# A change to a kernel

A Trainium2 kernel in raw Bass. Each change is traced through the code before it is run; then its result is given, and at the end why.

## The inputs

From the reference program:

~~~python
D_MODEL = 1024
BATCH = 1
SEQ = 1024
DEPTH = 1
DEC_BATCH = 1
DEC_SEQ = 256
PAST_LEN = 128
HEAD_DIM = 64
N_HEADS = 8
N_KV_HEADS = 2
GQ = N_HEADS // N_KV_HEADS
Q_DIM = N_HEADS * HEAD_DIM
KV_DIM = N_KV_HEADS * HEAD_DIM
WINDOW = 128
BLK = 128
N_BUCKETS = 32
MAX_DISTANCE = 128
D_INNER = 1024
SSD_HEAD_DIM = 64
N_SSD_HEADS = D_INNER // SSD_HEAD_DIM
N_SSD_GROUPS = 2
HPG = N_SSD_HEADS // N_SSD_GROUPS
D_STATE = 64
CHUNK = 128
CONV_WIDTH = 5
CONV_PAD = CONV_WIDTH // 2
BC_DIM = N_SSD_GROUPS * D_STATE
CONV_DIM = D_INNER + 2 * BC_DIM
N_EGROUPS = 4
EXPERTS_PER_GROUP = 4
N_EXPERTS = N_EGROUPS * EXPERTS_PER_GROUP
TOP_K_INNER = 2
D_EXPERT = 256
PLE_DIM = 256
EPS = 1e-6
SPLIT_SIZES = [Q_DIM, KV_DIM, KV_DIM, D_INNER, CONV_DIM, N_SSD_HEADS, N_SSD_HEADS, D_MODEL, D_MODEL]
IN_COLS = int(sum(SPLIT_SIZES))
SPLITS = [int(s) for s in np.cumsum(SPLIT_SIZES)[:-1]]
kernel_name = "hybrid_swa_ssd_hmoe_encoder"
~~~

The reference program's inputs, by name, type and shape:

~~~text
x_prompt: float32 [1, 1024, 1024]
x_sample: float32 [1, 256, 1024]
p_prompt: float32 [1, 1, 1024, 256]
p_sample: float32 [1, 1, 256, 256]
g_mix: float32 [1, 1024]
w_in: float32 [1, 1024, 5152]
rel_bias: float32 [32, 8]
attn_sink: float32 [1, 8]
w_attn_out: float32 [1, 512, 1024]
conv_w: float32 [1, 5, 1280]
conv_b: float32 [1, 1280]
a_log_f: float32 [1, 16]
a_log_b: float32 [1, 16]
dt_bias_f: float32 [1, 16]
dt_bias_b: float32 [1, 16]
d_skip: float32 [1, 16]
ssd_norm_g: float32 [1, 1024]
w_ssd_out: float32 [1, 1024, 1024]
w_out: float32 [1, 1024, 1024]
g_ffn: float32 [1, 1024]
router_g: float32 [1, 1024, 4]
router_g_b: float32 [1, 4]
router_e: float32 [1, 1024, 16]
router_e_b: float32 [1, 16]
w_gate_up: float32 [1, 16, 1024, 512]
w_down: float32 [1, 16, 256, 1024]
g_ple: float32 [1, 1024]
w_ple_gate: float32 [1, 1024, 1024]
w_ple_proj: float32 [1, 256, 1024]
g_final: float32 [1024]
~~~

## The kernel

This version passes the check below. Parts that the changes do not touch are left out, as marked.

~~~python
from contextlib import ExitStack
import numpy as np
import concourse.bass as bass
from concourse import mybir
F32 = mybir.dt.float32
F32R = mybir.dt.float32r
I32 = mybir.dt.int32
U32 = mybir.dt.uint32
ALU = mybir.AluOpType
ACT = mybir.ActivationFunctionType
AX = mybir.AxisListType
ds = bass.ds
P = 128
D = 1024
SEQS = (1024, 256)
T = sum(SEQS)
NT = T // P
# ... lines 18 to 38 left out
N_EXP = 16
# ... lines 40 to 52 left out
C_ID, C_REV, C_INCU, C_INCL, C_GT, C_LT, C_ONE = (P * n for n in range(7))
# ... lines 54 to 117 left out
def warm_up(pe, k, bank, count):
    ident = k.const[:, C_ID:C_ID + P]
    for _ in range(count):
        pe.matmul(bank.rearrange("p (a n) -> p a n", a=4), ident, ident.unsqueeze(1).to_broadcast([P, 4, P]),
# ... lines 122 to 152 left out
class TileNorm:
    def __init__(self, k, tag, gain, o_gain, o_stats):
# ... lines 155 to 158 left out
        self.g_in, self.half_set, self.squared, self.scaled, self.rstd, self.normed = k.sems(
            None, *(f"{tag}_{n}" for n in ("g_in", "half_set", "squared", "scaled", "rstd", "normed")))
    def load(self, sp):
        sp.dma_start(self.gb[:, :], self.gain.partition_broadcast(P)).then_inc(self.g_in, 16)
    def square(self, act, t, x, junk):
        act.activation(junk, x, ACT.Square, accum_out=self.st[:, t, 0:1]).then_inc(self.squared, 1)
# ... lines 165 to 167 left out
    def root(self, pool, t):
        pool.wait_ge(self.scaled, t + 1)
        pool.tensor_tensor(self.st[:, t, 2:3], self.st[:, t, 1:2], self.nh[:, :], ALU.pow).then_inc(self.rstd, 1)
    def scale(self, dve, t):
        dve.wait_ge(self.squared, t + 1)
        dve.tensor_scalar(self.st[:, t, 1:2], self.st[:, t, 0:1], 1.0 / D, EPS, ALU.mult, ALU.add).then_inc(self.scaled, 1)
    def apply(self, dve, t, x, out):
        if t == 0:
            dve.wait_ge(self.g_in, 16)
        dve.wait_ge(self.rstd, t + 1)
# ... lines 178 to 187 left out
def stage_project_conv(k, hi, lo):
    nc, d = k.nc, k.d
    with ExitStack() as ctx:
# ... lines 191 to 199 left out
        w_hi, w_lo, mm_done, padded, conv_step, conv_read, silu_done, turned, tok_copied = k.sems(
# ... lines 201 to 205 left out
        ident = k.const[:, C_ID:C_ID + P]
# ... lines 207 to 232 left out
        def _(act):
# ... lines 234 to 244 left out
            def silu(c, s):
                act.wait_ge(conv_read, c + 3)
                act.wait_ge(turned, 3 * c + 1)
# ... lines 248 to 272 left out
        def _(pe):
# ... lines 274 to 279 left out
            def turn(c, s):
                pe.wait_ge(silu_done, c + 3)
                for n, (a, m) in enumerate(GROUPS):
                    pe.wait_ge(tok_copied, 3 * c + n + 1)
                    for j in range(m):
                        mm = pe.transpose(tb[(s + n) % 2][:, j, :], xc[:, s, (a + j) * P:(a + j + 1) * P], ident)
                    mm.then_inc(turned, 1)
            pe.sem_inc(mm_done, 2)
            pe.sem_inc(turned, 6)
# ... lines 289 to 299 left out
        def _(dve):
# ... lines 301 to 315 left out
            def tokens(c, s, i):
                dve.wait_ge(stored[s], 16 * (i + 1))
                for n, (a, m) in enumerate(GROUPS):
                    dve.wait_ge(turned, 3 * c + n + 7)
# ... lines 320 to 346 left out
class Decays:
# ... lines 348 to 357 left out
    def vector(self, dve):
# ... lines 359 to 386 left out
        for n in range(2):
            dve.tensor_tensor(q.cf[:, n, :, :], q.dt[:, :, n * 16:(n + 1) * 16], q.e0[:, n, :, :], ALU.mult)
            for g in range(2):
                rows = slice(g * 64, (g + 1) * 64)
# ... lines 391 to 564 left out
def pe_token_tile(pe, out, hi, lo, t, w, c, ktiles=KT):
    for kk in range(ktiles):
        n, half = c * (ktiles // 2) + kk // 2, slice((kk % 2) * 512, (kk % 2) * 512 + 512)
# ... lines 568 to 571 left out
        mm = pe.matmul(out, lo[:, kk, :], w.hi[n][:, half], start=False, stop=(kk == ktiles - 1))
    return mm
def stage_norm_project_z(k, hi, lo):
    nc, d = k.nc, k.d
    with ExitStack() as ctx:
# ... lines 577 to 592 left out
        tile_done, silued, wd_in, wd_h, wd_l, dt_done, dt_copied, dt_turned, turned, hi_s, lo_s = k.sems(
            ctx, "z_tile", "z_silu", "wd_in", "wd_h", "wd_l", "dt_done", "dt_copied", "dt_turned", "z_turned", "z_hi", "z_lo")
        ident = k.const[:, C_ID:C_ID + P]
# ... lines 596 to 617 left out
        def _(act):
            def square(t):
                act.wait_ge(x_in[t % 2], 16 * (t // 2 + 1))
                if t >= 2:
                    act.wait_ge(norm.squared, t - 1)
                norm.square(act, t, xin[t % 2][:, :], junk[t % 2][:, :])
            def split(t):
                act.wait_ge(turned, t + 1)
# ... lines 626 to 658 left out
        def _(pe):
            def turn(t):
# ... lines 661 to 663 left out
                for c in range(KT):
                    mm = pe.transpose(tp[:, c, :], xn[t % 2][:, c * P:(c + 1) * P], ident)
                mm.then_inc(turned, 1)
# ... lines 667 to 686 left out
        def _(dve):
            def normed(t):
                norm.scale(dve, t)
                if t >= 2:
                    dve.wait_ge(turned, t - 1)
# ... lines 692 to 708 left out
def stage_attention(k, att_hi, att_lo):
    nc, d = k.nc, k.d
    with ExitStack() as ctx:
# ... lines 712 to 728 left out
        names = ("v_in", "v_zero", "v_turned", "v_copied", "sink_in", "sink_neg", "score_done", "scored", "step",
                 "probs", "turned", "pt_ready", "pv_done", "att_done", "att_turned", "att_hi_s",
                 "att_lo_s", "ready", "pv_step")
        (v_in, v_zero, v_turned, v_copied, sink_in, sink_neg, score_done, scored, step, probs,
         turned, pt_ready, pv_done, att_done, att_turned, att_hi_s, att_lo_s, ready, pv_step) = k.sems(
             ctx, *(f"att_{n}" for n in names))
        ident = k.const[:, C_ID:C_ID + P]
# ... lines 736 to 743 left out
        def first(n):
# ... lines 745 to 766 left out
        def _(pe):
            pe.sem_inc(score_done, 4)
            pe.sem_inc(turned, 8)
# ... lines 770 to 772 left out
            for t in range(NT):
                if t >= 2:
                    pe.wait_ge(v_copied, t - 1)
                pe.transpose(tp[t % 2][:, 0:P], vt[:, t * P:(t + 1) * P], ident).then_inc(v_turned, 1)
# ... lines 777 to 786 left out
            def turn(n, s, g, m):
# ... lines 788 to 790 left out
                for b in range(3):
                    mm = pe.transpose(tp[m % 2][:, b * P:(b + 1) * P], sc[:, g, m, b * P:(b + 1) * P], ident)
                mm.then_inc(turned, 1)
            def weigh(n, s, g, m, seq):
                pe.wait_ge(pt_ready, 4 * (2 * n + g) + m + 3)
                if g == 0 and m == 0:
                    pe.wait_ge(att_done, n + 1)
                hd = (4 * g + m) * HEAD
                for b in range(3):
                    mm = pe.matmul(pv[:, hd:hd + HEAD], pt[:, m % 2, b * P:(b + 1) * P],
                                   vn[:, ds(n + seq + b, 1), g * HEAD:(g + 1) * HEAD].rearrange("p a n -> p (a n)"),
                                   start=(b == 0), stop=(b == 2))
                mm.then_inc(pv_done, 1)
            def values(n, s, g, seq):
                turn(n, s, g, 0)
                for m in range(1, GQ):
                    turn(n, s, g, m)
                    weigh(n, s, g, m - 1, seq)
                weigh(n, s, g, GQ - 1, seq)
            def out(n, s):
                pe.wait_ge(att_done, n + 2)
                pe.wait_ge(att_lo_s, n + 1)
                for m in range(4):
                    mm = pe.transpose(ap_[:, m, :], att[:, s, m * P:(m + 1) * P], ident)
                mm.then_inc(att_turned, 1)
            def body(n, tables, seq, after):
                score(n, 0, 1)
                values(n, 0, 0, seq)
                if not first(n):
# ... lines 820 to 834 left out
        def _(act):
# ... lines 836 to 844 left out
            def copies(n, g):
                for m in range(GQ):
                    act.wait_ge(turned, 4 * (2 * n + g) + m + 9)
# ... lines 848 to 852 left out
            def body(n, tables, seq, after):
                copies(n, 0)
                exps(n, 1)
                if not first(n):
# ... lines 857 to 869 left out
        def _(dve):
# ... lines 871 to 881 left out
            def stats(n, g, table):
                u = 2 * n + g
                dve.wait_ge(score_done, u + 5)
                dve.wait_ge(turned, 4 * u + 4)
# ... lines 886 to 911 left out
            def body(n, tables, seq, after):
                stats(n, 1, tables[0])
                sums(n, 0, 0)
                if not first(n):
# ... lines 916 to 929 left out
def stage_gated(k, tag, hi, lo, ktiles, unit0, gate0, add, out_sbuf=None):
# ... lines 931 to 1040 left out
def stage_ssd_states(k, q):
    nc, d = k.nc, k.d
    sf, sb = q.st
    with ExitStack() as ctx:
        o = O_W
        xb = [k.at(f"sst_x{s}", [P, D + P], F32, o + s * 4608) for s in range(2)]
        xd = [[k.at(f"sst_xd{n}{s}", [P, D], F32, o + 9216 + (2 * n + s) * 4096) for s in range(2)] for n in range(2)]
# ... lines 1048 to 1059 left out
        def scale(eng, n, i, s, done):
# ... lines 1061 to 1063 left out
            eng.tensor_tensor(xd[n][s][:, :].rearrange("p (h e) -> p h e", e=SSD_HEAD),
# ... lines 1065 to 1067 left out
        def _(pe):
            pe.sem_inc(state_mm, 2)
            warm_up(pe, k, pp[0][0][:, :], 4)
            with pe.Fori(0, NT // 2) as i:
                for s in range(2):
# ... lines 1073 to 1076 left out
                    for n in range(2):
                        for g in range(2):
                            mm = pe.matmul(pp[n][s][g * 64:(g + 1) * 64, :], xb[s][:, D + g * 64:D + (g + 1) * 64],
                                           xd[n][s][:, g * 512:(g + 1) * 512], start=True, stop=True)
# ... lines 1081 to 1088 left out
                    act.activation(of_chunk(sf, t + 1), pp[0][s][:, :], ACT.Copy)
                    act.activation(of_chunk(sb, t), pp[1][s][:, :], ACT.Copy).then_inc(saved, 1)
        def carry(eng, n, to, frm, at, done, m, heads=(0, HPG)):
            st, (h0, h1) = q.st[n], heads
            part = tmp[n][:, h0 * SSD_HEAD:h1 * SSD_HEAD]
            def slot(at):
                return of_chunk(st, at)[:, h0 * SSD_HEAD:h1 * SSD_HEAD]
            eng.tensor_tensor(part.rearrange("p (h e) -> p h e", e=SSD_HEAD),
                              slot(frm).rearrange("p (h e) -> p h e", e=SSD_HEAD),
                              per_head(of_chunk(q.et[:, n, :, :], at)[:, h0:h1]), ALU.mult).then_inc(done, 1)
            eng.wait_ge(done, 2 * m + 1)
            eng.tensor_tensor(slot(to), slot(to), part, ALU.add).then_inc(done, 1)
            eng.wait_ge(done, 2 * m + 2)
        near, far = (0, 5), (5, HPG)
        @block.vector
        def _(dve):
            dve.memset(sf[:, 0, :], 0.0)
            def body(i, s, forward):
                scale(dve, 0, i, s, scaled_f)
                if forward:
                    t = 2 * i + s - 2
                    dve.wait_ge(saved, t + 3)
                    carry(dve, 0, t + 1, t, t, chain_f, t - 1)
            for c in range(4):
                body(c // 2, c % 2, c == 3)
            with dve.Fori(2, QB // 2) as i:
                for s in range(2):
                    body(i, s, True)
            body(QB // 2, 0, True)
            body(QB // 2, 1, False)
            dve.wait_ge(saved, NT + 2)
            for m, p in enumerate(range(QB - 2, 0, -1)):
                carry(dve, 1, p, p + 1, p, chain_near, m, near)
            dve.memset(sf[:, QB, :], 0.0)
        @block.gpsimd
        def _(pool):
            pool.memset(sb[:, NT, :], 0.0)
            with pool.Fori(0, NT // 2) as i:
                for s in range(2):
                    scale(pool, 1, i, s, scaled_b)
            pool.wait_ge(saved, NT + 2)
            for m, p in enumerate(range(QB - 2, 0, -1)):
                carry(pool, 1, p, p + 1, p, chain_far, m, far)
            pool.memset(sb[:, QB, :], 0.0)
def stage_ssd_scan(k, q, y_hi, y_lo):
    nc, d = k.nc, k.d
    sf, sb = q.st
    with ExitStack() as ctx:
        at = [O_W]
        def tile(name, shape, dtype=F32):
            size = 4 * int(np.prod(shape[1:]))
            if at[0] < O_SSD and at[0] + size > O_SSD:
                at[0] = O_ST
            x = k.at("scan_" + name, shape, dtype, at[0])
            at[0] += -(-size // 32) * 32
            return x
        xs = tile("x", [P, D])
        zs = tile("z", [P, D])
        hs = [tile(f"h{s}", [P, 2, 512]) for s in range(2)]
        bc = [tile(f"bc{s}", [P, 2, P]) for s in range(2)]
        xw = [tile(f"xw{s}", [P, 2, D]) for s in range(2)]
        xd = tile("xd", [P, D])
        rf = [tile(f"rf{s}", [P, 4, P]) for s in range(2)]
        rb = [tile(f"rb{s}", [P, 4, P]) for s in range(2)]
        mu = [tile(f"mu{s}", [P, 4, P]) for s in range(2)]
        ml = [tile(f"ml{s}", [P, 4, P]) for s in range(2)]
        cbm = tile("cbm", [P, 2, 2, P])
        y = tile("y", [P, D])
        t2 = tile("t2", [P, D])
        gain = k.at("scan_gain", [P, D], F32, O_KEEP)
        dsk = tile("dsk", [P, N_SSD])
        stat = tile("stat", [P, 3, 2])
        nh = tile("nh", [P, 2])
        assert at[0] <= 229368, at[0]
        seg = [ctx.enter_context(nc.psum_tensor(f"scan_seg{s}", [P, 4, P], F32)) for s in range(2)]
        cbp = ctx.enter_context(nc.psum_tensor("scan_cb", [P, 2, P], F32))
        yp = ctx.enter_context(nc.psum_tensor("scan_y", [P, D], F32))
        yo = ctx.enter_context(nc.psum_tensor("scan_yo", [P, 2, 512], F32))
# ... lines 1167 to 1176 stand in the diff
            return x.rearrange("p (h e) -> p h e", e=width)
        def chunks(eng, body):
            body(0, 0, True, False)
            with eng.Fori(0, NT // 2 - 1) as i:
                body(2 * i + 1, 1, False, False)
                body(2 * i + 2, 0, False, False)
            body(NT - 1, 1, False, True)
        def wait_past(eng, sem, count):
            if not (isinstance(count, int) and count < 1):
                eng.wait_ge(sem, count)
        block = ctx.enter_context(nc.Block())
        @block.sync
        def _(sp):
            sp.dma_start(gain[:, :], d["norm_g"].partition_broadcast(P)).then_inc(par_in, 16)
            sp.dma_start(dsk[:, :], d["d_skip"].partition_broadcast(P)).then_inc(par_in, 16)
            def load(t, s):
                wait_past(sp, yo_done, 2 * t - 2)
                wait_past(sp, x_read, 2 * t)
                sp.dma_start(xs[:, :], d["xtok"][ds(t * P, P), 0:D]).then_inc(x_in, 16)
                sp.dma_start(bc[s][:, :, :], d["bc"][:, ds(t * P, P)].rearrange("(m p) t -> p m t", p=P)).then_inc(bh_in[s], 16)
                sp.dma_start(hs[s][:, 0, :], of_chunk(sf, t)).then_inc(bh_in[s], 16)
                sp.dma_start(hs[s][:, 1, :], of_chunk(sb, t + 1)).then_inc(bh_in[s], 16)
            def body(t, s, first, last):
                if not last:
                    load(t + 1, 1 - s)
                wait_past(sp, gated, t)
                sp.dma_start(zs[:, :], d["ztok"][ds(t * P, P), :]).then_inc(z_in, 16)
            load(0, 0)
            chunks(sp, body)
        @block.gpsimd
        def _(pool):
            pool.memset(nh[:, :], -0.5).then_inc(nh_set, 1)
            def spans(t, quad):
                wait_past(pool, seg_done, 4 * t + quad - 1)
                for r, mask, first in ((rf, C_INCU, 0), (rb, C_INCL, 16)):
                    m = k.const[:, mask:mask + P].unsqueeze(1).to_broadcast([P, 4, P])
                    h = of_chunk(q.dta[:, :, first + 4 * quad:first + 4 * quad + 4], t)
                    ins = pool.tensor_tensor(r[quad % 2][:, :, :], m, per_head(h, P), ALU.mult)
# ... lines 1215 to 1229 stand in the diff
                    root(t - 1)
# ... lines 1231 to 1244 stand in the diff
            def sums(t, quad):
                n = 4 * t + quad
                pe.wait_ge(r_ready, n + 1)
                wait_past(pe, exped, n - 1)
                out = seg[quad % 2][:, :, :]
                pe.matmul(out, k.const[:, C_GT:C_GT + P], rf[quad % 2][:, :, :], start=True, stop=False)
                pe.matmul(out, k.const[:, C_LT:C_LT + P], rb[quad % 2][:, :, :], start=False, stop=True).then_inc(seg_done, 1)
            def cb(t, s):
                pe.wait_ge(bh_in[s], 24 * (t - s) + 48)
                wait_past(pe, cb_masked, t)
                for g in range(2):
                    mm = pe.matmul(cbp[:, g, :], bc[s][g * 64:(g + 1) * 64, 0, :], bc[s][g * 64:(g + 1) * 64, 1, :],
                                   start=True, stop=True)
                    if g == 0:
                        mm.then_inc(cb_half, 1)
                        pe.wait_ge(cb_half, t + 1)
                mm.then_inc(cb_done, 1)
# ... lines 1262 to 1281 stand in the diff
                    mm = pe.matmul(yo[:, g, :], bc[s][g * 64:(g + 1) * 64, 1, :], hs[s][g * 64:(g + 1) * 64, n, :],
                                   start=True, stop=True)
                mm.then_inc(yo_done, 1)
            def turn(t, r):
                pe.wait_ge(ydone, t + 1)
                wait_past(pe, lo_done, 2 * t + r)
                for m in range(4):
                    c = 4 * r + m
# ... lines 1290 to 1296 stand in the diff
                sums(t, 3)
                if not last:
                    cb(t + 1, 1 - s)
                apply(t, s, 2)
                if not first:
                    turn(t - 1, 0)
                if not last:
                    sums(t + 1, 0)
                apply(t, s, 3)
                if not first:
                    turn(t - 1, 1)
                carried(t, s, 0)
                if not last:
                    sums(t + 1, 1)
                carried(t, s, 1)
            warm_up(pe, k, yo[:, 0, :], 4)
            cb(0, 0)
            sums(0, 0)
            sums(0, 1)
            chunks(pe, body)
            turn(NT - 1, 0)
            turn(NT - 1, 1)
        @block.scalar
        def _(act):
            def exp(t, quad):
                n = 4 * t + quad
                act.wait_ge(seg_done, n + 1)
                wait_past(act, m_used, n - 1)
                act.activation(mu[quad % 2][:, :, :], seg[quad % 2][:, :, :], ACT.Exp).then_inc(exped, 1)
            def split(t, r):
                act.wait_ge(turned, 2 * t + r + 1)
                act.activation(y_hi[:, 4 * r:4 * r + 4, ds(t * P, P)], tr[:, :, :], ACT.Copy).then_inc(hi_done, 1)
            def squares(t):
                act.wait_ge(gated, t + 1)
                for g in range(2):
                    ins = act.activation(t2[:, g * 512:(g + 1) * 512], y[:, g * 512:(g + 1) * 512], ACT.Square,
                                         accum_out=stat[:, 0, g:g + 1])
                ins.then_inc(squared, 1)
            def body(t, s, first, last):
                exp(t, 1)
                exp(t, 2)
                if not first:
                    squares(t - 1)
                exp(t, 3)
                if not first:
                    split(t - 1, 0)
                if not last:
                    exp(t + 1, 0)
                if not first:
                    split(t - 1, 1)
            exp(0, 0)
            chunks(act, body)
            squares(NT - 1)
            split(NT - 1, 0)
            split(NT - 1, 1)
        @block.vector
        def _(dve):
            dve.wait_ge(par_in, 32)
            def weigh(t, quad):
                n = 4 * t + quad
                dve.wait_ge(exped, n + 1)
                wait_past(dve, m_used, n - 1)
                for out, half in ((ml, 1), (mu, 0)):
                    ins = dve.tensor_tensor(out[quad % 2][:, :, :], mu[quad % 2][:, :, :],
                                            cbm[:, half, quad // 2, :].unsqueeze(1).to_broadcast([P, 4, P]), ALU.mult)
                ins.then_inc(m_ready, 1)
            def rest(t, r):
                dve.wait_ge(hi_done, 2 * t + r + 1)
                dve.tensor_tensor(y_lo[:, 4 * r:4 * r + 4, ds(t * P, P)], tr[:, :, :],
                                  y_hi[:, 4 * r:4 * r + 4, ds(t * P, P)].bitcast(F32), ALU.subtract).then_inc(lo_done, 1)
            def weigh_x(t, s):
                dve.wait_ge(x_in, 16 * (t + 1))
                wait_past(dve, m_used, 4 * t - 4)
                for n in range(2):
                    ins = dve.tensor_tensor(heads(xw[s][:, n, :]), heads(xs[:, :]),
                                            per_head(of_chunk(q.dt[:, :, n * 16:(n + 1) * 16], t)), ALU.mult)
                ins.then_inc(x_dt, 1)
                dve.wait_ge(x_dt, t + 1)
                dve.sem_inc(x_read, 1)
            def mask_cb(t):
                dve.wait_ge(cb_done, t + 1)
                wait_past(dve, m_ready, 4 * t)
                for half, mask in ((0, C_INCU), (1, C_INCL)):
                    ins = dve.tensor_tensor(cbm[:, half, :, :], cbp[:, :, :],
                                            k.const[:, mask:mask + P].unsqueeze(1).to_broadcast([P, 2, P]), ALU.mult)
                ins.then_inc(cb_masked, 1)
            def forward(t):
                dve.wait_ge(yo_done, 2 * t + 1)
                wait_past(dve, turned, 2 * t)
                dve.tensor_tensor(heads(y[:, :]), yo[:, :, :].rearrange("p g (h e) -> p (g h) e", e=SSD_HEAD),
                                  per_head(of_chunk(q.inc_f, t)), ALU.mult).then_inc(yo_read, 1)
            def within(t):
                dve.wait_ge(m_used, 4 * t + 4)
                dve.wait_ge(yo_read, 2 * t + 1)
                dve.tensor_tensor(y[:, :], yp[:, :], y[:, :], ALU.add).then_inc(y_read, 1)
            def backward(t):
                dve.wait_ge(yo_done, 2 * t + 2)
# ... lines 1394 to 1400 stand in the diff
                dve.wait_ge(z_in, 16 * (t + 1))
                dve.tensor_tensor(y[:, :], y[:, :], zs[:, :], ALU.mult).then_inc(gated, 1)
            def norm(t):
                dve.wait_ge(squared, t + 1)
                dve.tensor_scalar(stat[:, 1, :], stat[:, 0, :], 1.0 / 512, EPS, ALU.mult, ALU.add).then_inc(var, 1)
                dve.wait_ge(rstd, t + 1)
                for g in range(2):
                    c = slice(g * 512, (g + 1) * 512)
                    dve.scalar_tensor_tensor(out=y[:, c], in0=y[:, c], scalar=stat[:, 2, g:g + 1], in1=gain[:, c],
# ... lines 1410 to 1424 stand in the diff
                if not first:
                    rest(t - 1, 0)
                if not last:
                    dve.wait_ge(cb_masked, t + 2)
                    weigh(t + 1, 0)
                if not first:
                    rest(t - 1, 1)
                forward(t)
            mask_cb(0)
            weigh_x(0, 0)
# ... lines 1435 to 1442 stand in the diff
            rest(NT - 1, 1)
class Routing:
    def __init__(self, k):
        o = O_KEEP + 3008
        self.logits = k.at("logits", [P, NT, 20], F32, o)
        self.weight = k.at("pair_weight", [P, 2, NT], F32, o + 800)
        self.slot = k.at("pair_slot", [P, 2, NT], I32, o + 896)
        self.expert = k.at("block_expert", [P, NBLK], I32, o + 992)
        self.ids = k.at("token_ids", [P, NT], I32, o + 1152)
def tile_views(k, tag, offset):
    return [k.at(f"{tag}_hi_done", [P, KT, T], F32, offset), k.at(f"{tag}_lo_done", [P, KT, T], F32, offset + KT * T * 4)]
def by_ktile(x):
    return x.rearrange("p (k n) -> p k n", k=KT)
def stage_out_route(k, mixed, hi, lo, x1, r):
    nc, d = k.nc, k.d
    with ExitStack() as ctx:
        w = ResidentUnits(k, "out", U_OUT, [O_ST + 4096 * j for j in range(4)])
        xin = [k.at(f"out_x{s}", [P, D], F32, O_ST + 4096 * (4 + s)) for s in range(2)]
        rw = k.at("nr_rw", [P, KT, 20], F32, O_ST + 6 * 4096)
        rb = k.at("nr_rb", [P, 20], F32, O_ST + 6 * 4096 + 640)
        norm = TileNorm(k, "nr", d["g_ffn"], O_R2 + 10 * 4096, O_ST + 6 * 4096 + 736)
        h2, turned_h2 = tile_views(k, "out", O_R1)
        zp = [ctx.enter_context(nc.psum_tensor(f"out_p{b}", [P, D], F32)) for b in range(2)]
        tp = ctx.enter_context(nc.psum_tensor("nr_tp", [P, KT, P], F32))
        lp = ctx.enter_context(nc.psum_tensor("nr_lg", [P, NT, 20], F32))
        x_in = k.sems(ctx, "out_x_in0", "out_x_in1")
        tile_done, added, m_hi, m_lo, par_in, stored, turned, copied, routed = k.sems(
            ctx, "out_tile", "out_added", "out_m_hi", "out_m_lo", "nr_par_in", "nr_stored", "nr_turned", "nr_copied",
            "nr_routed")
        ident = k.const[:, C_ID:C_ID + P]
        block = ctx.enter_context(nc.Block())
        @block.sync
        def _(sp):
            w.load(sp)
            norm.load(sp)
            sp.dma_start(rw[:, :, :], d["router"]).then_inc(par_in, 16)
            sp.dma_start(rb[:, :], d["router_b"].partition_broadcast(P)).then_inc(par_in, 16)
            sp.dma_start(r.ids[:, :], d["ids"]).then_inc(par_in, 16)
            for t in range(NT):
                if t >= 2:
                    sp.wait_ge(added, t - 1)
                sp.dma_start(xin[t % 2][:, :], d["x"][t * P:(t + 1) * P, :]).then_inc(x_in[t % 2], 16)
                if t >= 2:
                    sp.wait_ge(norm.normed, t - 1)
                    sp.dma_start(by_ktile(d["h2"][(t - 2) * P:(t - 1) * P, :]), of_tile(h2, t - 2)).then_inc(stored, 16)
            for t in (NT - 2, NT - 1):
                sp.wait_ge(norm.normed, t + 1)
                sp.dma_start(by_ktile(d["h2"][t * P:(t + 1) * P, :]), of_tile(h2, t)).then_inc(stored, 16)
            sp.wait_ge(stored, 16 * NT)
        @block.gpsimd
        def _(pool):
            for n in range(1, 8, 2):
                w.split_lo(pool, n)
            norm.ready(pool)
            for t in range(NT):
                norm.root(pool, t)
        @block.scalar
        def _(act):
            for t in range(NT):
                act.activation(of_tile(hi, t), of_tile(mixed, t), ACT.Copy).then_inc(m_hi, 1)
                for n in range(2 * t, min(2 * t + 2, 8)):
                    w.split_hi(act, n)
            for t in range(NT + 1):
                if t < NT:
                    act.wait_ge(added, t + 1)
                    norm.square(act, t, by_ktile(x1[:, t, :]), of_tile(turned_h2, t))
                if t:
                    act.wait_ge(turned, t)
                    act.activation(of_tile(turned_h2, t - 1), tp[:, :, :], ACT.Copy).then_inc(copied, 1)
        @block.tensor
        def _(pe):
            def turn(t):
                pe.wait_ge(norm.normed, t + 1)
                if t:
                    pe.wait_ge(copied, t)
                for c in range(KT):
                    mm = pe.transpose(tp[:, c, :], h2[:, c, t * P:(t + 1) * P], ident)
                mm.then_inc(turned, 1)
# ... lines 1521 to 1561 left out
def stage_route(k, r):
    nc, d = k.nc, k.d
    with ExitStack() as ctx:
# ... lines 1565 to 1577 left out
        nb, upto, first, ones = (tile(n, [P, N_EXP]) for n in ("nb", "upto", "first", "ones"))
# ... lines 1579 to 1595 left out
        p_in, p_turned, hi_s, lo_s, pp_done, pp_copied = k.sems(
            ctx, *(f"pp_{n}" for n in ("p_in", "turned", "hi", "lo", "done", "copied")))
        ident = k.const[:, C_ID:C_ID + P]
# ... lines 1599 to 1612 left out
        def _(dve):
# ... lines 1614 to 1664 left out
            step(dve.tensor_tensor(first[:, :], upto[:, :], nb[:, :], ALU.subtract))
            step(dve.tensor_tensor(off[:, :, :], pp[0][:, 0:160].rearrange("p (t e) -> p t e", t=NT), base[:, 0:NT, :], ALU.add))
            step(dve.scalar_tensor_tensor(out=off[:, :, :], in0=first[:, :].unsqueeze(1).to_broadcast([P, NT, N_EXP]),
# ... lines 1668 to 1695 left out
        def _(pe):
# ... lines 1697 to 1702 left out
            def turn(m):
                if m >= 2:
                    pe.wait_ge(lo_s, m - 1)
                for t in (2 * m, 2 * m + 1):
                    for c in range(kt):
                        mm = pe.transpose(tp[m % 2][:, c, t % 2, :], pin[:, t, c * P:(c + 1) * P], ident)
# ... lines 1709 to 1735 left out
def stage_experts(k, r):
    nc, d = k.nc, k.d
    with ExitStack() as ctx:
# ... lines 1739 to 1754 left out
        yp = ctx.enter_context(nc.psum_tensor("ex_yp", [P, D], F32))
# ... lines 1756 to 1765 left out
        ident = k.const[:, C_ID:C_ID + P]
# ... lines 1767 to 1821 left out
        def _(pool):
# ... lines 1823 to 1825 left out
            def gather(b, s):
                pool.indirect_dma_start(out=xg[s][:, :], out_offset=None, in_=d["h2"],
                                        in_offset=bass.IndirectOffsetOnAxis(ap=idx[s][:, 0:1].bitcast(U32), axis=0)
                                        ).then_inc(x_in[s], 16)
            for b in range(2):
                may_gather(b, b)
                gather(b, b)
            split_lo(pool, 0, 0, 1)
            split_lo(pool, 0, 0, 3)
            def body(b, s, more):
                if more:
# ... lines 1837 to 1840 left out
                    if more > 1:
                        gather(b + 2, s)
# ... lines 1843 to 1845 left out
        def _(pe):
            def turn_x(b, s):
                pe.wait_ge(x_in[s], 8 * (b - s) + 16)
                pe.wait_ge(x_lo, b + 1)
                for c in range(KT):
                    mm = pe.transpose(tx[:, c, :], xg[s][:, c * P:(c + 1) * P], ident)
                mm.then_inc(x_turned, 1)
            def gate_up(b, s):
                pe.wait_ge(x_lo, b + 2)
                pe.wait_ge(hid_done, b + 1)
                for n in range(4):
                    pe.wait_ge(w_lo[n], b + 1)
                    for j in range(2):
                        kk, c = 2 * n + j, slice(512 * j, 512 * j + 512)
# ... lines 1860 to 1863 left out
            def down(b, s):
                pe.wait_ge(a_lo, b + 2)
                pe.wait_ge(y_copied, b + 1)
                for n in range(2):
                    pe.wait_ge(w_lo[4 + n], b + 1)
                    for h in range(2):
                        c = slice(512 * h, 512 * h + 512)
                        pe.matmul(yp[:, c], ah[:, n, :], whi[s][:, 4 + n, c], start=(n == 0), stop=False)
                        pe.matmul(yp[:, c], ah[:, n, :], wlo[s][:, 4 + n, c], start=False, stop=False)
                        mm = pe.matmul(yp[:, c], al[:, n, :], whi[s][:, 4 + n, c], start=False, stop=(n == 1))
                    mm.then_inc(w_used[4 + n], 1)
            def turn_a(b):
                pe.wait_ge(hid_done, b + 3)
                pe.wait_ge(a_lo, b + 1)
                for c in range(2):
                    mm = pe.transpose(ta[:, c, :], hid[:, c * P:(c + 1) * P], ident)
# ... lines 1880 to 1890 left out
            warm_up(pe, k, yp[:, 0:512], 5)
# ... lines 1892 to 1895 left out
        def _(act):
# ... lines 1897 to 1905 left out
            def y_copy(b, s):
                act.wait_ge(w_used[5], b + 3)
                act.wait_ge(stored[s], 8 * (b - s) + 16)
                act.activation(ys[s][:, :], yp[:, :], ACT.Copy).then_inc(y_copied, 1)
# ... lines 1910 to 1936 left out
            def hidden(b, s):
                dve.wait_ge(silu, b + 1)
                dve.wait_ge(a_lo, b + 1)
                dve.tensor_tensor(hid[:, :], gu[s][:, F:2 * F], act_t[:, :], ALU.mult).then_inc(hid_done, 1)
            def a_rest(b):
                dve.wait_ge(a_hi, b + 1)
                dve.tensor_tensor(al[:, :, :], ta[:, :, :], ah[:, :, :].bitcast(F32), ALU.subtract).then_inc(a_lo, 1)
            def body(b, s, more):
                if more:
                    split_lo(dve, b + 1, 1 - s, 0)
                    split_lo(dve, b + 1, 1 - s, 2)
                hidden(b, s)
                if more:
                    x_rest(b + 1)
                a_rest(b)
                split_hi(dve, b, s, 4)
                split_hi(dve, b, s, 5)
                split_lo(dve, b, s, 4)
            split_lo(dve, 0, 0, 0)
            split_lo(dve, 0, 0, 2)
            x_rest(0)
            blocks(dve, body)
def stage_output(k, r, x):
    nc, d = k.nc, k.d
    with ExitStack() as ctx:
        halves = [k.at(f"g_{n}", [P, NT, KT, P], F32R, O_R1 + h * NT * 4096) for h, n in enumerate(("hi", "lo"))]
        first, second = (k.at(f"g_{n}", [P, NT, D], F32, O_R1 + h * NT * 4096) for h, n in enumerate(("first", "second")))
        hi, lo = halves
        w = ResidentUnits(k, "pg", U_PG, [O_ST + 4096 * j for j in range(4)])
        xn = [k.at(f"cm_xn{s}", [P, D], F32, O_ST + 4096 * (4 + s)) for s in range(2)]
        norm = TileNorm(k, "cn", d["g_ple"], O_CONST + 512, O_KEEP + 1024)
        final = TileNorm(k, "fn", d["g_final"], O_R2 + 10 * 4096, O_KEEP + 1248)
        tp = [ctx.enter_context(nc.psum_tensor(f"cm_tp{s}", [P, KT, P], F32)) for s in range(2)]
        zp = [ctx.enter_context(nc.psum_tensor(f"pg_z{b}", [P, D], F32)) for b in range(2)]
        y_in = [k.sems(ctx, f"cm_in{n}0", f"cm_in{n}1") for n in range(2)]
        p_in = k.sems(ctx, "pg_p_in0", "pg_p_in1")
        combined, part, turned, hi_s, lo_s = k.sems(ctx, *(f"cm_{n}" for n in ("combined", "part", "turned", "hi", "lo")))
        tile_done, sig, gated, added, stored = k.sems(ctx, "pg_tile", "pg_sig", "pg_gated", "pg_added", "pg_stored")
        ident = k.const[:, C_ID:C_ID + P]
        block = ctx.enter_context(nc.Block())
        @block.sync
        def _(sp):
            def store(t):
                out = d["y_prompt"][0, t * P:(t + 1) * P, :] if t < QB else d["y_sample"][0, (t - QB) * P:(t - QB + 1) * P, :]
                sp.wait_ge(final.normed, t + 1)
                sp.dma_start(out, first[:, t, :]).then_inc(stored, 16)
            norm.load(sp)
            for n in range(2):
                sp.wait_ge(y_in[n][0], 16)
            w.load(sp)
            final.load(sp)
            for t in range(NT):
                sp.wait_ge(tile_done, t + 1)
                if t >= 2:
                    sp.wait_ge(p_in[t % 2], 16 * (t // 2))
                sp.dma_start(second[:, t, :], d["pp"][t * P:(t + 1) * P, :]).then_inc(p_in[t % 2], 16)
                if t:
                    store(t - 1)
            store(NT - 1)
            sp.wait_ge(stored, 16 * NT)
        @block.gpsimd
        def _(pool):
            def gather(t):
                if t >= 2:
                    pool.wait_ge(combined, t - 1)
                for n, view in enumerate((first, second)):
                    pool.indirect_dma_start(out=view[:, t, :], out_offset=None, in_=d["y_slots"],
                                            in_offset=bass.IndirectOffsetOnAxis(ap=r.slot[:, n, t:t + 1].bitcast(U32), axis=0)
                                            ).then_inc(y_in[n][t % 2], 16)
            for n in (norm, final):
                n.ready(pool)
            gather(0)
            gather(1)
            norm.root(pool, 0)
            norm.root(pool, 1)
            w.split_lo(pool, 1)
            w.split_lo(pool, 3)
            gather(2)
# ... lines 2015 to 2026 stand in the diff
            def square(t):
                act.wait_ge(combined, t + 1)
                if t >= 2:
                    act.wait_ge(turned, t - 1)
                norm.square(act, t, x[:, t, :], xn[t % 2][:, :])
            def split(t):
                act.wait_ge(turned, t + 1)
                act.activation(hi[:, t, :, :], tp[t % 2][:, :, :], ACT.Copy).then_inc(hi_s, 1)
            square(0)
            square(1)
            split(0)
            for n in range(8):
                w.split_hi(act, n)
            for t in range(NT + 1):
                if t + 1 < NT:
                    split(t + 1)
                if t:
                    act.wait_ge(tile_done, t)
                    act.activation(first[:, t - 1, :], zp[(t - 1) % 2][:, :], ACT.Sigmoid).then_inc(sig, 1)
                if t + 2 < NT:
                    square(t + 2)
                if t:
                    act.wait_ge(added, t)
                    final.square(act, t - 1, x[:, t - 1, :], first[:, t - 1, :])
        @block.tensor
        def _(pe):
            def turn(t):
                pe.wait_ge(norm.normed, t + 1)
                if t >= 2:
                    pe.wait_ge(lo_s, t - 1)
                for c in range(KT):
                    mm = pe.transpose(tp[t % 2][:, c, :], xn[t % 2][:, c * P:(c + 1) * P], ident)
                mm.then_inc(turned, 1)
            warm_up(pe, k, zp[0][:, 0:512], 6)
            turn(0)
            for t in range(NT):
                if t + 1 < NT:
                    turn(t + 1)
                pe.wait_ge(lo_s, t + 1)
                if t >= 2:
                    pe.wait_ge(sig, t - 1)
                for c in range(2):
                    mm = pe_token_tile(pe, zp[t % 2][:, c * 512:(c + 1) * 512], hi[:, t, :, :], lo[:, t, :, :], t, w, c)
                mm.then_inc(tile_done, 1)
        @block.vector
        def _(dve):
            def combine(t):
                for n, view in enumerate((first, second)):
                    dve.wait_ge(y_in[n][t % 2], 16 * (t // 2 + 1))
                    if n:
                        dve.wait_ge(part, t + 1)
                    xt = x[:, t, :]
                    dve.scalar_tensor_tensor(out=xt, in0=view[:, t, :], scalar=r.weight[:, n, t:t + 1], in1=xt,
                                             op0=ALU.mult, op1=ALU.add).then_inc(combined if n else part, 1)
            def rest(t):
                dve.wait_ge(hi_s, t + 1)
                dve.tensor_tensor(lo[:, t, :, :], tp[t % 2][:, :, :], hi[:, t, :, :].bitcast(F32), ALU.subtract
                                  ).then_inc(lo_s, 1)
            def add_pp(t):
                dve.wait_ge(p_in[t % 2], 16 * (t // 2 + 1))
                dve.wait_ge(sig, t + 1)
                dve.tensor_tensor(first[:, t, :], first[:, t, :], second[:, t, :], ALU.mult).then_inc(gated, 1)
                dve.wait_ge(gated, t + 1)
                xt = x[:, t, :]
                dve.tensor_tensor(xt, xt, first[:, t, :], ALU.add).then_inc(added, 1)
            combine(0)
            norm.scale(dve, 0)
            combine(1)
            norm.apply(dve, 0, x[:, 0, :], xn[0][:, :])
            norm.scale(dve, 1)
            norm.apply(dve, 1, x[:, 1, :], xn[1][:, :])
            rest(0)
            for n in range(0, 8, 2):
                w.split_lo(dve, n)
            for t in range(NT + 1):
                if t + 1 < NT:
                    rest(t + 1)
                if t + 2 < NT:
# ... lines 2105 to 2110 left out
                if t:
                    final.scale(dve, t - 1)
                    final.apply(dve, t - 1, x[:, t - 1, :], first[:, t - 1, :])
# ... lines 2114 to 2193 left out
~~~

## The check

Each version is built for the chip and then run in the instruction-level simulator with its race detector on. The run must end, and the outputs must be finite and agree with the reference within bounds. A version can fail by a data race, a semaphore race, a deadlock, NaN or inf, wrong values, a read of memory that it has not written, or a refusal by the build. The simulator fills memory that was never written with NaN and refuses most reads of bytes that still belong to an earlier tile.

## Change 1, to the kernel above

~~~diff
--- before.py
+++ after.py
@@ -1167,10 +1167,10 @@
         tr = ctx.enter_context(nc.psum_tensor("scan_tr", [P, 4, P], F32))
         bh_in = k.sems(ctx, "scan_bh_in0", "scan_bh_in1")
         names = ("par_in", "nh_set", "x_in", "z_in", "x_dt", "x_skip", "x_read", "r_ready", "seg_done", "exped", "m_ready",
-                 "m_used", "cb_done", "cb_masked", "yo_done", "yo_read", "skip_done", "y_read", "turned", "hi_done",
+                 "m_used", "cb_done", "cb_masked", "yo_done", "yo_read", "skipped", "y_read", "turned", "hi_done",
                  "lo_done", "y_step", "gated", "squared", "var", "rstd", "ydone", "cb_half")
         (par_in, nh_set, x_in, z_in, x_dt, x_skip, x_read, r_ready, seg_done, exped, m_ready, m_used, cb_done, cb_masked,
-         yo_done, yo_read, skip_done, y_read, turned, hi_done, lo_done, y_step, gated, squared, var, rstd, ydone,
+         yo_done, yo_read, skipped, y_read, turned, hi_done, lo_done, y_step, gated, squared, var, rstd, ydone,
          cb_half) = k.sems(ctx, *(f"scan_{n}" for n in names))
         ident = k.const[:, C_ID:C_ID + P]
         def heads(x, width=SSD_HEAD):
@@ -1215,15 +1215,22 @@
                 ins.then_inc(r_ready, 1)
             def skip(t):
                 pool.wait_ge(x_in, 16 * (t + 1))
-                wait_past(pool, skip_done, t)
+                wait_past(pool, skipped, t)
                 pool.tensor_tensor(heads(xd[:, :]), heads(xs[:, :]), per_head(dsk[:, :]), ALU.mult).then_inc(x_skip, 1)
                 pool.wait_ge(x_skip, t + 1)
                 pool.sem_inc(x_read, 1)
+            def add_skip(t):
+                pool.wait_ge(x_skip, t + 1)
+                pool.wait_ge(yo_read, 2 * t + 2)
+                pool.tensor_tensor(t2[:, :], t2[:, :], xd[:, :], ALU.add).then_inc(skipped, 1)
             def root(t):
                 pool.wait_ge(var, t + 1)
                 pool.tensor_tensor(stat[:, 2, :], stat[:, 1, :], nh[:, :], ALU.pow).then_inc(rstd, 1)
             def body(t, s, first, last):
+                if not first:
+                    add_skip(t - 1)
                 spans(t, 3)
+                skip(t)
                 if not last:
                     spans(t + 1, 0)
                 if not first:
@@ -1231,14 +1238,13 @@
                 if not last:
                     spans(t + 1, 1)
                     spans(t + 1, 2)
-                    skip(t + 1)
             pool.wait_ge(par_in, 32)
             pool.wait_ge(nh_set, 1)
             spans(0, 0)
             spans(0, 1)
             spans(0, 2)
-            skip(0)
             chunks(pool, body)
+            add_skip(NT - 1)
             root(NT - 1)
         @block.tensor
         def _(pe):
@@ -1262,20 +1268,15 @@
             def apply(t, s, quad):
                 if quad == 0:
                     pe.wait_ge(x_dt, t + 1)
+                    wait_past(pe, y_read, t)
                 pe.wait_ge(m_ready, 4 * t + quad + 1)
                 for m in range(4):
                     c = slice((4 * quad + m) * SSD_HEAD, (4 * quad + m + 1) * SSD_HEAD)
-                    pe.matmul(yp[:, c], mu[quad % 2][:, m, :], xw[s][:, 0, c], start=False, stop=False)
+                    pe.matmul(yp[:, c], mu[quad % 2][:, m, :], xw[s][:, 0, c], start=(m == 0 and quad % 2 == 0),
+                              stop=False)
                     mm = pe.matmul(yp[:, c], ml[quad % 2][:, m, :], xw[s][:, 1, c], start=False,
                                    stop=(m == 3 and quad % 2 == 1))
                 mm.then_inc(m_used, 1)
-            def skip(t):
-                pe.wait_ge(x_skip, t + 1)
-                wait_past(pe, y_read, t)
-                for g in range(2):
-                    c = slice(g * 512, (g + 1) * 512)
-                    mm = pe.matmul(yp[:, c], ident, xd[:, c], start=True, stop=False)
-                mm.then_inc(skip_done, 1)
             def carried(t, s, n):
                 wait_past(pe, yo_read, 2 * t + n)
                 for g in range(2):
@@ -1290,7 +1291,6 @@
                     mm = pe.transpose(tr[:, m, :], y[:, c * P:(c + 1) * P], ident)
                 mm.then_inc(turned, 1)
             def body(t, s, first, last):
-                skip(t)
                 apply(t, s, 0)
                 sums(t, 2)
                 apply(t, s, 1)
@@ -1394,7 +1394,7 @@
                 dve.tensor_tensor(heads(t2[:, :]), yo[:, :, :].rearrange("p g (h e) -> p (g h) e", e=SSD_HEAD),
                                   per_head(of_chunk(q.inc_b, t)), ALU.mult).then_inc(yo_read, 1)
             def gate(t):
-                dve.wait_ge(yo_read, 2 * t + 2)
+                dve.wait_ge(skipped, t + 1)
                 dve.wait_ge(y_read, t + 1)
                 dve.tensor_tensor(y[:, :], y[:, :], t2[:, :], ALU.add).then_inc(y_step, 1)
                 dve.wait_ge(y_step, 2 * t + 1)
@@ -1410,15 +1410,15 @@
                                              op0=ALU.mult, op1=ALU.mult).then_inc(ydone if g else y_step, 1)
             def body(t, s, first, last):
                 if not first:
+                    backward(t - 1)
                     within(t - 1)
-                    backward(t - 1)
                 weigh(t, 1)
+                weigh(t, 2)
                 if not first:
                     gate(t - 1)
-                weigh(t, 2)
+                weigh(t, 3)
                 if not first:
                     norm(t - 1)
-                weigh(t, 3)
                 if not last:
                     mask_cb(t + 1)
                     weigh_x(t + 1, 1 - s)
@@ -1435,8 +1435,8 @@
             dve.wait_ge(cb_masked, 1)
             weigh(0, 0)
             chunks(dve, body)
+            backward(NT - 1)
             within(NT - 1)
-            backward(NT - 1)
             gate(NT - 1)
             norm(NT - 1)
             rest(NT - 1, 0)
@@ -2015,12 +2015,12 @@
             w.split_lo(pool, 5)
             w.split_lo(pool, 7)
             for t in range(NT + 1):
+                if t + 3 < NT:
+                    gather(t + 3)
                 if t + 2 < NT:
                     norm.root(pool, t + 2)
                 if t:
                     final.root(pool, t - 1)
-                if t + 3 < NT:
-                    gather(t + 3)
         @block.scalar
         def _(act):
             act.preload_act_table(ACT.Sigmoid)
~~~

### Trace

1. The hunks, in order.
- Semaphore `skip_done` is renamed `skipped`.
- Pool `skip(t)` waits on `skipped`. The new `add_skip(t)` does `t2 += xd` on Pool and increments `skipped`. The body gains `add_skip(t - 1)` and `skip(t)`.
- Pool loses `skip(t + 1)` and the prologue `skip(0)`; the tail gains `add_skip(NT - 1)`.
- PE `apply` gains the `y_read` wait at quad 0 and `start=(m == 0 and quad % 2 == 0)` on `yp`. PE `skip`, the identity matmul into `yp`, is removed with its waits on `x_skip` and `y_read`.
- The PE body loses `skip(t)`.
- DVE `gate` waits on `skipped` instead of `yo_read`.
- DVE body: `backward` before `within`, `gate` after `weigh(t, 2)`, `norm` after `weigh(t, 3)`.
- DVE tail: the same swap.
- `stage_output`: Pool `gather(t + 3)` moves ahead of both roots.

2. Are the `yp` flags right? `yp` is [128, 1024] fp32, 4096 bytes, two banks. Quad q writes columns 256q to 256q+255, so quads 0, 1 fill the first bank and 2, 3 the second. The Trainium skill, "PSUM — Partial Sum Buffer", states that a first matmul clears the written-bits of its whole bank on the quadrants written, and that a later matmul overwrites where the bit is clear and adds where it is set. Quad 0, m 0 clears the bank on all 128 partitions; columns 64 to 511 are then overwritten by `mu` and added to by `ml`. Quad 2 repeats this. The sums come out right.

3. Removed waits. `y_read >= t` now stands in `apply(t, s, 0)`, ahead of every `yp` write of chunk t. `within(t - 1)` increments it on completion. PE no longer reads `xd`, so `x_skip` is not needed there.

4. `xd`. `skip(t)` overwrites it after `skipped >= t`, the completion of `add_skip(t - 1)`. `add_skip(t)` reads it after `x_skip >= t + 1`. Operands are SBUF fp32 on Pool, which is legal. `skipped` has one incrementer: 1 after `add_skip(0)`, 10 after `add_skip(9)`, matching `gate(9)`.

5. `t2`, writes in order: `backward(t)`, `add_skip(t)`, read by `gate(t)`, junk from `squares(t)`, then `backward(t + 1)`.
- `add_skip(t)` waits `yo_read >= 2t + 2`; increments alternate `forward`, `backward` on DVE, so that value is `backward(t)`. With t = 0 it is 2, with t = 9 it is 20.
- `gate(t)` waits `skipped >= t + 1`.
- `squares(t)` waits `gated >= t + 1`, the end of `gate(t)`.
- `backward(t + 1)` opens DVE body t + 2. `norm(t)` in body t + 1 waited `squared >= t + 1` earlier on that queue. Two lines of `backward` belong to the diff context and are unchanged.
Each link has a semaphore.

6. `y`. `forward(t)` writes it; `within(t)` waits `yo_read >= 2t + 1`; `gate(t)` waits `y_read >= t + 1`. Running `backward` first adds a second increment, but 2t + 1 is still reached by `forward(t)` alone on the same DVE stream. The sum is forward + `yp` + (backward + skip), the same terms as before.

7. `xs` and `x_read`. `load(t)` waits `x_read >= 2t`. Increments come from `weigh_x(u)` and `skip(u)`, each after `x_in >= 16(u + 1)`. Could `weigh_x(t)` stand in for a late `skip(t - 1)`? It needs load t, which needs the count first. For t = 1 only `weigh_x(0)` and `skip(0)` can make 2. The final value is fixed by `x_in`.

8. Deadlock, trip 0. Pool: `spans(0, 3)` needs `seg_done >= 2`, from the PE prologue. `skip(0)` needs `x_in >= 16`. `spans(1, 0)` needs `seg_done >= 3`, `sums(0, 2)` after `apply(0, 0)`, fed by `weigh(0, 0)`. Load 1 follows `skip(0)`, so `cb(1)` gets `bh_in[1] >= 48` and `weigh_x(1)` gets 32. Trip 0 runs through.

9. Deadlock, trip 1 and the middle.
- DVE `backward(0)` needs `yo_done >= 2`, `carried(0, s, 1)`. Ahead of it PE needs `yo_read >= 1` from `forward(0)` and `sums(1, 1)`, which needs `r_ready >= 6`: `spans(1, 1)` in Pool body 0.
- `add_skip(0)` opens Pool body 1. Ahead of it `spans(1, 2)` waits `seg_done >= 5`, `sums(1, 0)`, in PE body 0. It does not depend on DVE body 1.
- `gate(0)` follows `weigh(1, 2)`: `exped >= 7`, `sums(1, 2)`, after `apply(1, 0)`, which needs `y_read >= 1` from `within(0)`, earlier on DVE.
- `weigh(1, 3)` needs `exped >= 8`. ACT runs `squares(0)` first, needing `gated >= 1`, which precedes it on DVE. `exp(1, 3)` needs `sums(1, 3)`, hence `spans(1, 3)` right after `add_skip(0)`, and `m_used >= 6` from `apply(1, 1)`.
- `norm(0)` needs `rstd >= 1`. Pool runs `skip(1)`, then `spans(2, 0)` (`seg_done >= 7`), then `root(0)`. `skip(1)` needs only load 1.
- PE `cb(2)` needs load 2: `yo_done >= 2` and `x_read >= 4`, from `weigh_x(1)` and `skip(1)`. `cb_masked >= 2` came in body 0. None waits on `turn(0, 0)`.
- `gate(0)` needs z load 0; SP issues it after load 1. z load 1 follows load 2 and `gated >= 1`.
For t = 5 the offsets are identical: `gate(4)` needs `skipped >= 5`, `add_skip(4)` needs `yo_read >= 10`. No cycle forms.

10. Last trip. Pool body 9: `add_skip(8)`, `spans(9, 3)`, `skip(9)`, `root(8)`, then `add_skip(9)` waiting 20, then `root(9)`. DVE tail `backward(9)` needs `yo_done >= 20`, and supplies that 20 before `gate(9)`.

11. PSUM bank overlap from the swap. `backward(t - 1)` reads `yo` after both carried groups; `carried(t, s, 0)` waits `yo_read >= 2t`. `within(t - 1)` reads `yp` after `m_used >= 4t`, and PE holds off until `y_read`. `weigh` on `mu` keeps its `exped` and `m_used` waits.

12. `stage_output`. `gather(t + 3)` waits `combined >= t + 2`, so `combine(t + 1)`. For t = 0 that is the prologue `combine(1)`. For t = 1 it is `combine(2)`, needing `gather(2)` from the prologue. The DVE lines holding `combine(t + 2)` are left out. `norm.root(t + 2)` already waited on `scaled`, which needs `square(t + 2)` and `combined >= t + 3`, so the gather's wait is weaker than the wait that follows it. Only `norm.root(t)`, `final.root(t - 3)` and older roots can gate `combine(t + 1)`, and they precede it on Pool.

13. Does that wait protect `y_in`? `gather(t + 3)` increments `y_in[n][(t + 1) % 2]`. `combined >= t + 2` proves both DVE waits of tile t + 1 passed, so one DMA per semaphore is in flight. SP also waits `y_in[n][0] >= 16`; `gather(2)` is the next increment and its place is unchanged. Destinations `first[:, t + 3]` and `second[:, t + 3]` are disjoint from the tiles the roots serve.

14. Weighing. No fault was found in flags, counts or ordering. The riskiest new access is Pool's in-place write of `t2`, closed before by `pool.wait_ge(yo_read, 2 * t + 2)` and after by `dve.wait_ge(skipped, t + 1)`. Next is the partial-bank start on `yp`, closed by the written-bit rule. The version is expected to pass.

Verdict before the run: it passes the check (chance of passing: 82 in 100).

### Result

The version passed the check.

## Why change 1 passed

A near version deadlocked:

~~~text
DeadlockException: Deadlock detected!
simulate(): machine quiescent with 10 timeline(s) still parked — deadlock:
  Core 0: PL waits for an instruction of its own.
  The program has branches, so an instruction said to be still to come may never run.
  Core 0: PL is stuck at I-5485 (TensorTensor, kernel.py:1219): scan_skipped (Sem127) is 0 and must be >= 1. PL I-5524 (TensorTensor, kernel.py:1225) would add 1, but comes 10 instructions after this wait, on the same engine; 3 more instructions would add to it.
[cut]
~~~

From that version to this one:

~~~diff
--- before.py
+++ after.py
@@ -1228,7 +1228,8 @@
                 pool.tensor_tensor(stat[:, 2, :], stat[:, 1, :], nh[:, :], ALU.pow).then_inc(rstd, 1)
             def body(t, s, first, last):
-                spans(t, 3)
                 if not first:
                     add_skip(t - 1)
+                spans(t, 3)
+                skip(t)
                 if not last:
                     spans(t + 1, 0)
@@ -1238,5 +1239,4 @@
                     spans(t + 1, 1)
                     spans(t + 1, 2)
-                    skip(t + 1)
             pool.wait_ge(par_in, 32)
             pool.wait_ge(nh_set, 1)
@@ -1244,5 +1244,4 @@
             spans(0, 1)
             spans(0, 2)
-            skip(0)
             chunks(pool, body)
             add_skip(NT - 1)
@@ -1415,10 +1414,10 @@
                     within(t - 1)
                 weigh(t, 1)
+                weigh(t, 2)
                 if not first:
                     gate(t - 1)
-                weigh(t, 2)
+                weigh(t, 3)
                 if not first:
                     norm(t - 1)
-                weigh(t, 3)
                 if not last:
                     mask_cb(t + 1)
~~~

The easiest place to break was the Pool queue order around `xd`. `skip(t)` holds `wait_past(pool, skipped, t)`, and the only incrementer of `skipped` is `add_skip`, on the same Pool queue. The rule comes from the code and the message: a wait whose increment stands later on its own engine is never met.

The passing body puts `add_skip(t - 1)` ahead of `skip(t)`. Body 0 runs `skip(0)`, where `wait_past` emits no wait for a count of 0. Body 1 runs `add_skip(0)`, raising `skipped` to 1, then `skip(1)`, which needs 1. Body 9 runs `add_skip(8)`, then `skip(9)` needs 9.

The near version kept the prologue `skip(0)` and `skip(t + 1)` at the end of the body. Body 0 then issued `skip(1)`, waiting `skipped >= 1`, while `add_skip(0)` stood only in body 1. The message says this: PL stuck at I-5485, `scan_skipped` 0 and needing 1, with I-5524 adding 1 ten instructions later on the same engine. That wait stood in the first kernel too, on `skip_done`, which the PE `skip(t)` incremented from another queue.

The simulator pass does not settle behaviour on the chip (not run).

The trace in hindsight. The forecast was right. Step 4 tied `skip(t)` to the completion of `add_skip(t - 1)` and counted `skipped` to 10; steps 8 to 10 ran Pool in its printed order, `add_skip(0)` opening body 1 before `skip(1)`, which closes the near version's fault. One loose claim: step 9, "`skip(1)` needs only load 1", is false; it also waits `skipped >= 1`, met by `add_skip(0)` earlier on Pool. Step 12 rested on the left-out DVE lines holding `combine(t + 2)`; the pass settles that no deadlock forms there. The pass also settles, for the simulator, the `yp` start flags of step 2.

To carry over. When a change moves a semaphore's increment onto the engine that also waits on it, lay out that engine's queue for the prologue and the first two trips and check that each increment stands before the wait that needs it.
